# A change to a kernel

A Trainium2 kernel in raw Bass. Each change is traced through the code before it is run; then its result is given, and at the end why.

## The inputs

From the reference program:

~~~python
D_MODEL = 1024
BATCH = 1
SEQ = 512
DEPTH = 1
DEC_BATCH = 8
DEC_SEQ = 4
PAST_LEN = 2048
PAGE_SIZE = 128
HEAD_DIM = 64
POOL_WINDOWS = (2, 4, 8, 16)
POOL_GROUP = D_MODEL // 16
POOL_WIDTH = POOL_GROUP * len(POOL_WINDOWS)
POOL_BUF = max(POOL_WINDOWS) - 1
NSA_HEADS = D_MODEL // 128
NSA_KV_HEADS = 2
NSA_HPG = NSA_HEADS // NSA_KV_HEADS
NSA_WIDTH = NSA_HEADS * HEAD_DIM
KV_WIDTH = 2 * NSA_KV_HEADS * HEAD_DIM
CMP_BLOCK = 32
CMP_STRIDE = 16
SLC_BLOCK = 64
SLC_TOPK = 16
WINDOW = 512
SEL_Q_BLOCK = 32
WIN_Q_BLOCK = 128
MEM_TOKENS = 256
MEM_HEADS = 4
MEM_WIDTH = MEM_HEADS * HEAD_DIM
NUM_BUCKETS = 32
MAX_DISTANCE = 128
N_EXPERTS = 32
TOP_K = 4
D_FF = D_MODEL
SWIGLU_ALPHA = 1.702
SWIGLU_LIMIT = 7.0
MOE_BLOCK = 64
N_BRANCH = 3
EPS = 1e-6
IN_SPLITS = (POOL_WIDTH, NSA_WIDTH, MEM_WIDTH, KV_WIDTH, KV_WIDTH, KV_WIDTH, 3 * NSA_HEADS, N_BRANCH * D_MODEL)
D_IN = sum(IN_SPLITS)
SCALE = HEAD_DIM ** -0.5
kernel_name = "hybrid_pool_nsa_memxattn_moe_step"
~~~

The reference program's inputs, by name, type and shape:

~~~text
x_prompt: float32 [1, 512, 1024]
x_sample: float32 [8, 4, 1024]
cache_cmp_kv: float32 [1, 160, 128, 2, 2, 64]
cache_slc_kv: float32 [1, 160, 128, 2, 2, 64]
cache_win_kv: float32 [1, 8, 512, 2, 2, 64]
cache_mem_kv: float32 [1, 8, 256, 2, 4, 64]
state_pool: float32 [1, 8, 15, 256]
page_table: int32 [8, 16]
mem_prompt: float32 [1, 256, 1024]
rel_bias: float32 [32, 8]
norm1_g: float32 [1, 1024]
w_in: float32 [1, 1024, 4888]
nsa_qk_norm: float32 [1, 4, 64]
mem_qk_norm: float32 [1, 2, 64]
cmp_w: float32 [1, 2, 32, 64, 64]
cmp_pe: float32 [1, 2, 32, 64]
pool_w: float32 [1, 4, 64, 64]
pool_scale: float32 [1, 256]
mem_norm_g: float32 [1, 1024]
w_mem_kv: float32 [1, 1024, 512]
w_up_pool: float32 [1, 256, 1024]
w_up_nsa: float32 [1, 512, 1024]
w_up_mem: float32 [1, 256, 1024]
w_out: float32 [1, 1024, 1024]
norm2_g: float32 [1, 1024]
router_w: float32 [1, 1024, 32]
router_b: float32 [1, 32]
w_gu: float32 [1, 32, 1024, 2048]
b_gu: float32 [1, 32, 2048]
w_down: float32 [1, 32, 1024, 1024]
b_down: float32 [1, 32, 1024]
~~~

## The kernel

This version passes the check below. Parts that the changes do not touch are left out, as marked.

~~~python
import math
from contextlib import ExitStack
import numpy as np
import concourse.bass as bass
from concourse import mybir
F32 = mybir.dt.float32
BF16 = mybir.dt.bfloat16
I32 = mybir.dt.int32
U32 = mybir.dt.uint32
ALU = mybir.AluOpType
ACT = mybir.ActivationFunctionType
AX = mybir.AxisListType.X
D = 1024
NP_TOK = 512
NS = 8
TS = 4
NTOK = NP_TOK + NS * TS
NT = 5
ROWS = [128, 128, 128, 128, 32]
KD = D // 128
HD = 64
NH = 8
MH = 4
MEM = 256
EPS = 1e-6
NEG = -1e30
PAST = 2048
PAGE = 128
SUB = 16
NSUB = PAST // SUB
NCMP_S = NSUB - 1
NCMP_P = NP_TOK // SUB - 1
SHIFTS = NCMP_P + 8 * (NP_TOK // 128 - 1)
ROWF = SUB * 256
WTOK = 1560
NE = 32
BIASL = 640
CMPL = 1024
QSCALE = HD ** -0.5
HALF = NTOK // 2
TOPK = 4
SLOTS = 96
# ... lines 43 to 53 stand in the diff
def shape_constants():
    def bucket(dist):
        n = np.maximum(dist, 0)
        nf = np.maximum(n, 1).astype(np.float32)
        large = 16 + (np.log(nf / np.float32(16)) / np.float32(math.log(8.0)) * np.float32(16)).astype(np.int32)
        return np.where(n < 16, n, np.minimum(large, 31))
    def onehot(dist, rows):
        out = np.zeros((rows,) + dist.shape, np.float32)
        b = bucket(dist)
        for r in range(32):
            out[r] = (b == r)
        if rows > 32:
            out[:32] *= (dist >= 0)
            out[32] = (dist < 0)
        return out
    c = {}
    c["c_ident"] = np.eye(128, dtype=np.float32)
    c["c_before"] = np.triu(np.ones((128, 128), np.float32), 1)
    for name, dist in (("c_dist_desc", 511 - np.arange(BIASL)), ("c_dist_asc", np.arange(CMPL) - 511)):
        o = onehot(dist, 33)
        o = np.concatenate([o[:32], o[:32], o[:32], o[32:]], 0)
        c[name] = (o.view(np.uint32) >> 16).astype(np.uint16).view(np.int32)
    t = np.arange(TS)[:, None]
    col = np.arange(PAST)
    slc_key = (col % 128) * SUB + col // 128
    win_key = (np.arange(512) % 128) * 4 + np.arange(512) // 128
    tables = {
        "c_oh_slc": PAST + t - slc_key[None],
        "c_oh_win": 512 + t - win_key[None],
        "c_oh_cmp": PAST + t - (np.arange(NCMP_S)[None] * 16 + 31),
    }
    for name, dist in tables.items():
        o = onehot(dist, 32)
        c[name] = np.ascontiguousarray(o.transpose(1, 0, 2).reshape(128, -1))
    c["c_mask_win"] = np.ascontiguousarray(np.tile(
        np.where(512 + t - win_key[None] < 512, 0.0, NEG).astype(np.float32), (32, 1)))
    new = np.zeros((TS, 32, 32), np.float32)
    cols_t = np.arange(32) % TS
    for tt in range(TS):
        new[tt] = onehot(np.maximum(tt - cols_t, 0), 32)
    c["c_oh_new"] = new.reshape(128, 32)
    mask = np.zeros((128, 2, 32), np.float32)
# ... lines 96 to 125 left out
def lay_out(a):
    f = {}
    f["x_all"] = np.concatenate([a["x_prompt"][0], a["x_sample"].reshape(NS * TS, D)], 0)
# ... lines 129 to 131 left out
    q = w[:, q0:qm0].reshape(D, 2, 4, HD).transpose(0, 2, 1, 3).reshape(D, 512)
    gn = w[:, gn0:gb0].reshape(D, 3, 2, 4).transpose(0, 3, 2, 1).reshape(D, 24)
# ... lines 134 to 156 left out
    nsa = a["w_up_nsa"][0].reshape(2, 4, HD, D).transpose(1, 0, 2, 3).reshape(512, D)
# ... lines 158 to 162 left out
    f["w_gu"] = a["w_gu"][0].reshape(NE, 4, KD, 32, 2 * D).transpose(0, 1, 3, 2, 4).reshape(NE, 128, KD, 2 * D)
    f["b_gu"] = a["b_gu"][0]
    f["w_down"] = a["w_down"][0].reshape(NE, 4, KD, 32, D).transpose(0, 1, 3, 2, 4).reshape(NE, 128, KD, D)
# ... lines 166 to 171 left out
    f["state_pool"] = a["state_pool"][0]
    f["pages"] = np.repeat(np.asarray(a["page_table"]).T, PAGE // SUB, axis=0)
    return {k: np.ascontiguousarray(v) for k, v in f.items()}
OUTPUTS = {
    "y_prompt": (1, 512, 1024), "y_sample": (8, 4, 1024), "new_cmp_p": (1, 1, 512, 2, 2, 64),
    "new_slc_p": (1, 1, 512, 2, 2, 64), "new_win_p": (1, 1, 512, 2, 2, 64), "new_mem_p": (1, 1, 256, 2, 4, 64),
    "new_pool_p": (1, 1, 15, 256), "new_cmp_s": (1, 8, 4, 2, 2, 64), "new_slc_s": (1, 8, 4, 2, 2, 64),
    "new_win_s": (1, 8, 512, 2, 2, 64), "new_pool_s": (1, 8, 15, 256),
}
def build_program(nc, i, o, stop_after=99):
    ctx = ExitStack()
    with ctx:
        of_phase = []
        def sem(name):
            of_phase.append(nc.alloc_semaphore(name=name))
            return of_phase[-1]
        def lasting(name):
            return nc.alloc_semaphore(name=name)
        def phase_over():
            nc.clear_and_free_semaphores(list(of_phase))
            nc.all_engine_barrier()
            of_phase.clear()
        def scratch(name, shape, dt=F32):
            return nc.dram_tensor(name, shape, dt, kind="Internal").ap()
        arena = ctx.enter_context(nc.sbuf_tensor("arena", [128, 53000], F32))
        psum = ctx.enter_context(nc.psum_tensor("psum", [128, 8, 512], F32))
        cursor = [0]
        def take(*dims, dt=F32):
            n = int(np.prod(dims))
            words = n if dt in (F32, I32, U32) else -(-n // 2)
            at = arena[:, cursor[0]:cursor[0] + words]
            cursor[0] += words + words % 2
            assert cursor[0] <= 53000, cursor[0]
            if dt != F32:
                at = at.bitcast(dt)[:, 0:n]
            if len(dims) == 1:
                return at
            names = "abcd"[:len(dims)]
            return at.rearrange(f"p ({' '.join(names)}) -> p {' '.join(names)}",
                                **{n_: d_ for n_, d_ in zip(names, dims)})
        def bank(b, n=1):
# ... lines 213 to 219 stand in the diff
        cols = take(6)
        iota32 = take(32)
        sumsq, root, rinv = take(8), take(8), take(8)
        eps = take(1)
        rel_parts = take(8, dt=BF16)
        rel_rest, rel_part = take(8), take(8)
        moe_base = cursor[0]
        bias_cmp_p = arena[:, 53000 - 8 * SHIFTS:53000].rearrange("p (h m) -> p h m", h=8)
        w_gb_at = 53000 - 8 * SHIFTS - 6 * KD * 128
        hT = take(KD, NTOK)
        gates = take(NT, 24)
        oT_at = cursor[0]
        oT_nsa = take(4, NTOK)
        oT_mem = take(2, NTOK)
        oT_pool = take(2, NTOK)
        tail_base = cursor[0]
        qT = take(4, NTOK)
        qmT = take(2, NTOK)
        ksT = take(NTOK)
        kwT = take(NTOK)
        kmT = take(2, MEM)
        v_slc = take(NT, 128)
        v_win = take(NT, 128)
        zm = take(2, 512)
        kcT = take(NS + 1, 128)
        v_cmp = take(NS + 1, 128)
        phase_base = cursor[0]
        mT = take(KD, MEM)
        w_tok = take(KD, WTOK)
        w_mem = take(KD, 512)
        w_u_at = cursor[0]
        w_u = take(KD, 256)
        mem = take(2, D)
        xn = take(2, D)
        zt = arena[:, oT_at:oT_at + 2 * WTOK].rearrange("p (b n) -> p b n", b=2)
        zsq = take(D)
        gain_rows = take(1408)
        ss16, rt16, ri16 = take(16), take(16), take(16)
        desc_b = take(BIASL // 2, dt=I32).bitcast(BF16)
        asc_b = take(CMPL // 2, dt=I32).bitcast(BF16)
        rel97 = take(8, 128, dt=BF16)
        assert cursor[0] <= 53000 - 8 * SHIFTS
        mem_at, zsq_at, gain_at = 44454, 48550, 49574
        at_words = [mem_at + BIASL * h for h in range(6)] + [zsq_at + 256, gain_at]
        table = [arena[:, a:a + BIASL] for a in at_words]
        scr_desc = scratch("scr_desc", [8, 128 * BIASL])
        cursor[0] = phase_base
# ... lines 267 to 274 left out
        dT = take(2, NTOK)
# ... lines 276 to 280 left out
        early_base = cursor[0]
# ... lines 282 to 285 left out
        early_end = cursor[0]
# ... lines 287 to 338 left out
        rows_of = lambda n: ROWS[n] if n < NT else 128
# ... lines 340 to 342 left out
        tok_rows = lambda ap, n: ap[128 * n:128 * n + ROWS[n]]
# ... lines 344 to 369 left out
        with nc.Block() as block:
            @block.sync
            def _(sp):
# ... lines 373 to 396 left out
                for n in range(NT):
                    r = ROWS[n]
# ... lines 399 to 440 left out
            def _(act):
# ... lines 442 to 444 left out
                for n in range(7):
# ... lines 446 to 448 left out
                    act.activation(root[0:r, n:n + 1], sumsq[0:r, n:n + 1], ACT.Sqrt, bias=eps[0:r],
                                   scale=1.0 / D).then_inc(s_root, 1)
                def evacuate(n):
                    r = ROWS[n]
# ... lines 453 to 466 left out
                def heads_out(n):
                    r = ROWS[n]
# ... lines 469 to 481 left out
                for n in range(NT):
# ... lines 483 to 485 left out
                    act.activation(gates[0:ROWS[n], n], zt[0:ROWS[n], n % 2, 1536:WTOK], ACT.Sigmoid).then_inc(s_gn, 1)
# ... lines 487 to 527 left out
            def _(dve):
# ... lines 529 to 548 left out
                def head_norm(n):
                    r = rows_of(n)
                    heads = 16 if n < NT else 4
                    z = zt[0:r, n % 2, 0:D] if n < NT else zm[:, n - NT, 0:256]
                    g = gain_rows[0:r, 0:D] if n < NT else gain_rows[0:r, D:D + 256]
# ... lines 554 to 616 left out
            def _(pool):
                pool.wait_ge(s_rel, 48)
                bf16_parts(linked(pool, s_rp, [0]), pool, rel_parts, rel_rest, rel_part)
                for n in range(NT + 2):
# ... lines 621 to 625 left out
                    if n < NT:
                        pool.wait_ge(s_ze, 4 * n + 2)
                        z = zt[0:r, n % 2, 0:D]
# ... lines 629 to 641 left out
            def _(pe):
# ... lines 643 to 673 left out
                def heads(n):
                    pe.wait_ge(s_zn, n + 1)
                    if n < NT:
                        r = ROWS[n]
# ... lines 678 to 751 left out
        cursor[0] = phase_base + 16
# ... lines 753 to 759 left out
        assert cursor[0] <= early_base
        p2_end = cursor[0]
        cursor[0] = phase_base + 16
# ... lines 763 to 767 left out
        cursor[0] = max(cursor[0], p2_end)
# ... lines 769 to 786 left out
        assert cursor[0] <= early_base
        cursor[0] = early_base
        bias_slc = take(PAST)
        pT_wn = take(128)
        cursor[0] = early_end - 2 * ROWF
# ... lines 792 to 794 left out
        assert cursor[0] <= 53000 - 8 * SHIFTS
# ... lines 796 to 812 left out
        scr_hT = scratch("scr_hT", [128, KD * NTOK])
# ... lines 814 to 820 left out
        gate_scratch = scratch("gate_scratch", [NS * NH * TS, 3])
# ... lines 822 to 842 left out
        with nc.Block() as block:
# ... lines 844 to 950 left out
            def _(pe):
# ... lines 952 to 982 left out
                def blocks(s):
# ... lines 984 to 1001 left out
                for s in range(NS + 1):
                    tokens(s, 0)
                    if s:
                        blocks(s - 1)
# ... lines 1006 to 1010 left out
                blocks(NS)
# ... lines 1012 to 1025 left out
        C, M, S, W_ = range(4)
# ... lines 1027 to 1514 left out
        cursor[0] = phase_base
# ... lines 1516 to 1522 left out
        assert cursor[0] <= w_gb_at
        cursor[0] = w_gb_at
# ... lines 1525 to 1542 left out
        def turn_at(slot):
            return turns.index(slot) if slot in turns else None
        tile_no = lambda n: n if GROUPS_P[n][0] == MEMB else TILES + (n - TILES) // 3
        def done_tile(slot):
            j = turn_at(slot)
# ... lines 1548 to 1566 left out
        with nc.Block() as block:
            @block.sync
            def _(sp):
# ... lines 1570 to 1574 left out
                for n in range(NT):
                    sp.dma_start(x[0:ROWS[n], n], i["x_all"][128 * n:128 * n + ROWS[n]]).then_inc(s_x_again, 16)
# ... lines 1577 to 1598 left out
            def _(act):
# ... lines 1600 to 1636 left out
                for slot in range(SLOTS_P):
                    if (j := turn_at(slot)) is not None:
                        turned(j)
                    if (n := done_tile(slot - 2)) is not None:
                        finish(n)
                    if slot < len(q_steps):
                        exponentials(slot)
            @block.vector
            def _(dve):
# ... lines 1646 to 1708 left out
                for slot in range(SLOTS_P):
                    if (j := turn_at(slot)) is not None:
                        turned(j)
                    if slot < len(q_steps):
                        scores_of(slot, 0)
                    if 0 <= slot - 1 < len(q_steps):
                        scales(slot - 1)
                    if slot < len(q_steps):
                        scores_of(slot, 1)
            @block.tensor
            def _(pe):
# ... lines 1720 to 1791 left out
                for slot in range(SLOTS_P):
                    if (j := turn_at(slot)) is not None:
                        turn(j)
                    if slot < len(q_steps):
                        queries(slot)
                    if (j := turn_at(slot - 1)) is not None:
                        values(j)
        phase_over()
        cursor[0] = 50512
        g4 = take(NT, TOPK)
        slot_from = take(NBLK + 1, GROUPS_E, dt=U32)
        slot_row = take(NBLK + 1, GROUPS_E, dt=U32)
        slot_gate = take(NBLK + 1, GROUPS_E)
        e_row = take(NBLK + 2, dt=I32)
        n_used = take(2, dt=I32)
        e_match = take(NBLK + 1, dt=BF16)
        b_parts = take(2048, dt=BF16)
        hot_gate = take(NT, TOPK, NE)
        assert cursor[0] <= 53000
        cursor[0] = tail_base
        w_up = take(KD, D)
        w_out = take(KD, D)
        mixT = take(KD, NTOK)
        sig = take(2, NTOK)
        prod = take(2, NTOK)
        top = cursor[0]
        cursor[0] = tail_base
        x2n = take(2, D)
        sq2 = take(D)
        hT2 = take(2, KD, 128)
        bg = take(2048)
        g2_row = take(D)
        assert cursor[0] <= tail_base + KD * D
        cursor[0] = top
        router_w = take(KD, NE)
        router_b = take(NE)
        before = take(128)
        before_b, ones_b = take(128, dt=BF16), take(128, dt=BF16)
        iota128 = take(128)
        token1 = take(NT, TOPK)
        at_least = take(NE)
        logit = take(NT, NE)
        best = take(NT, 8)
        best_i = take(NT, 8, dt=U32)
        best_f = take(NT, TOPK)
        eg = take(NT, TOPK)
        eg_sum = take(NT)
        mask = take(NT, NE, dt=BF16)
        cnt_i = take(NE, dt=I32)
        nblk, ends, base_ = take(NE), take(NE), take(NE)
        comb = take(NT, NE)
        pos_f = take(NT * TOPK)
        slot_i, blk_i = take(NT * TOPK, dt=I32), take(NT * TOPK, dt=I32)
        slot_f, blk_f = take(NT, TOPK), take(NT, TOPK)
        hot_slot = take(2, TOPK, SLOTS)
        hot_blk = take(2, TOPK, 2, NBLK + 1)
        is_pad = take(NBLK + 1)
        over_f = take(NT, TOPK)
        spread = take(GROUPS_E, 128)
        slot_pair = take(2, NBLK + 1)
        eb = take(2)
        ebw = take(128)
        bf_r = take(2048)
        routing_base = cursor[0]
        hot = take(NT, TOPK, NE)
        hot_any = take(NT, TOPK, NE)
        gmat = take(NT, NE)
        gmT = take(NTOK)
# ... lines 1860 to 1869 stand in the diff
        cursor[0] = tail_base + 2 * KD * D + KD * NTOK
        xg = take(GROUPS_E, 256)
        cursor[0] = cursor_after
        def weights(e, t):
            if t < GU_PARTS:
                k = RING_W // 2048
                return i["w_gu"][e, :, k * t:k * t + k].rearrange("e p k n -> (e p) (k n)")
            k = RING_W // D
            t -= GU_PARTS
            return i["w_down"][e, :, k * t:k * t + k].rearrange("e p k n -> (e p) (k n)")
        g_wu, g_wo = sem("g_wu"), sem("g_wo")
        g_rc = sem("g_rc")
        g_g2 = sem("g_g2")
        g_xz = sem("g_xz")
        r_g4, r_gm = sem("r_g4"), sem("r_gm")
        r_gmt, r_gme = sem("r_gmt"), sem("r_gme")
        g_pp = sem("g_pp")
        g_sg = sem("g_sg")
        g_pr = sem("g_pr")
        g_mx = sem("g_mx")
        x_p = sem("x_p")
        x_a = sem("x_a")
        x_sq, x_rt = sem("x_sq"), sem("x_rt")
        x_n = sem("x_n")
        x_st = [sem(f"x_st{n}") for n in range(2)]
        x_tp, x_te = sem("x_tp"), sem("x_te")
        x_lg, x_le = sem("x_lg"), sem("x_le")
        r_mx, r_ex, r_mk, r_cnt, r_rank, r_hs, r_hu, r_eb, r_ebp, r_bg, r_bp = (
            sem("r_" + n) for n in ("mx", "ex", "mk", "cnt", "rank", "hs", "hu", "eb", "ebp", "bg", "bp"))
        r_sp, r_sq = sem("r_sp"), sem("r_sq")
        s_d5 = sem("s_d5")
        UPK = [(0, 2), (2, 6), (6, 8)]
        oT_of = lambda k: oT_pool[:, k] if k < 2 else oT_nsa[:, k - 2] if k < 6 else oT_mem[:, k - 6]
        two = lambda ap: ap.rearrange("p (h n) -> p h n", h=2)
        with nc.Block() as block:
            @block.sync
            def _(sp):
                sp.dma_start(w_up, i["w_up"].rearrange("(k p) n -> p k n", p=128)).then_inc(g_wu, 16)
                for u in range(6, 24):
                    sp.wait_ge(g_pp, u - 5)
                    sp.dma_start(w_gb[:, u % 6], i["w_gb"][u // 3, u % 3].rearrange("p (k n) -> p k n", k=KD)
# ... lines 1911 to 1926 left out
                for n in range(NT):
# ... lines 1928 to 1933 left out
                    sp.dma_start(scr_h[128 * n:128 * n + ROWS[n]], x2n[0:ROWS[n], n % 2]).then_inc(x_st[n % 2], 16)
# ... lines 1935 to 1952 left out
            def _(act):
# ... lines 1954 to 1959 left out
                for n in range(NT):
                    r = ROWS[n]
# ... lines 1962 to 1966 left out
                    act.activation(root[0:r, n:n + 1], sumsq[0:r, n:n + 1], ACT.Sqrt, bias=eps[0:r], scale=1.0 / D
# ... lines 1968 to 1970 left out
                for n, (cols_n, b) in enumerate(((512, 2), (NTOK - 512, 3))):
# ... lines 1972 to 1974 left out
            def _(dve):
# ... lines 1976 to 1989 left out
                def residual(n):
                    r = ROWS[n]
# ... lines 1992 to 1995 left out
                def norm2(n):
                    r = ROWS[n]
# ... lines 1998 to 2006 left out
                def to_hT2(n):
                    r = ROWS[n]
# ... lines 2009 to 2022 left out
                for n in range(NT):
# ... lines 2024 to 2028 left out
                    dve.tensor_tensor(logit[0:ROWS[n], n], bank(6)[0:ROWS[n], 0:NE], router_b[0:ROWS[n]], ALU.add
# ... lines 2030 to 2058 left out
                link(dve.tensor_scalar(ebw[0:NBLK + 1, 0:NE], ends[0:NBLK + 1], cols[0:NBLK + 1, 0:1], None, ALU.is_le))
                link(dve.tensor_reduce(eb[0:NBLK + 1, 0:1], ebw[0:NBLK + 1, 0:NE], AX, ALU.add))
                link(dve.tensor_scalar(eb[0:NBLK + 1, 0:1], eb[0:NBLK + 1, 0:1], float(NE - 1), None, ALU.min))
                dve.tensor_copy(ebw[0:NBLK + 1], eb[0:NBLK + 1, 0:1].to_broadcast([NBLK + 1, 128])).then_inc(r_eb, 1)
# ... lines 2063 to 2081 left out
                for n in range(NT):
                    r, s = ROWS[n], n % 2
# ... lines 2084 to 2086 left out
                    link(dve.tensor_tensor(hot_blk[0:r, s, :, 1], iota128[0:r, 0:NBLK + 1].unsqueeze(1).to_broadcast([r, TOPK, NBLK + 1]),
                                           wide(blk_f[0:r, n], NBLK + 1), ALU.is_equal))
                    dve.tensor_tensor(hot_slot[0:r, s], iota128[0:r, 0:SLOTS].unsqueeze(1).to_broadcast([r, TOPK, SLOTS]),
                                      wide(slot_f[0:r, n], SLOTS), ALU.is_equal)
                    link(dve.tensor_tensor(hot_blk[0:r, s, :, 0], hot_blk[0:r, s, :, 1], wide(token1[0:r, n], NBLK + 1), ALU.mult))
                    dve.tensor_tensor(hot_blk[0:r, s, :, 1], hot_blk[0:r, s, :, 1], wide(g4[0:r, n], NBLK + 1), ALU.mult
                                      ).then_inc(r_hs, 1)
                dve.wait_ge(r_ebp, 1)
                link(dve.tensor_copy(e_row[:, 0:NBLK], bank(6)[:, 64:64 + NBLK]))
                link(dve.tensor_scalar(e_match, bank(6)[:, 64:65 + NBLK], cols[:, 2:3], None, ALU.is_equal))
                dve.wait_ge(r_hu, NT)
                slots = bank(7)[0:SLOTS, 128:129 + NBLK]
                pair = slot_pair[0:SLOTS]
                link(dve.tensor_scalar(is_pad[0:SLOTS], slots, 0.0, FAR + 1.0, ALU.is_equal, ALU.mult))
                dve.tensor_copy(pair[:, 1], bank(7)[0:SLOTS, 129 + NBLK:130 + 2 * NBLK])
                dve.scalar_tensor_tensor(pair[:, 0], slots, -1.0, is_pad[0:SLOTS], ALU.add, ALU.add).then_inc(r_sp, 1)
                dve.wait_ge(r_sq, 1)
                wide_rows = bank(0)[:, 0:GROUPS_E * 2 * (NBLK + 1)].rearrange("p (g v b) -> p v b g", g=GROUPS_E, v=2)
# ... lines 2105 to 2108 left out
            def _(pe):
# ... lines 2110 to 2131 left out
                def mix_out(n):
                    r = ROWS[n]
# ... lines 2134 to 2140 left out
                def router(n):
                    r, s = ROWS[n], n % 2
# ... lines 2143 to 2150 left out
                def logits(n):
                    r, s = ROWS[n], n % 2
# ... lines 2153 to 2168 left out
                for n in range(NT):
                    mm = pe.matmul(bank(4)[:, 0:NE], ones_b[0:ROWS[n]], mask[0:ROWS[n], n], start=(n == 0), stop=(n == NT - 1))
                mm.then_inc(r_cnt, 1)
                for n in range(NT):
                    for m in range(n + 1):
                        w = before_b[0:ROWS[m]] if m == n else ones_b
                        mm = pe.matmul(bank(5)[:, 32 * n:32 * n + 32], w, mask[0:ROWS[m], m], start=(m == 0), stop=(m == n))
                mm.then_inc(r_rank, 1)
                pe.wait_ge(r_eb, 1)
                pe.matmul(bank(6)[:, 64:65 + NBLK], ebw[0:NBLK + 1], ident[0:NBLK + 1, 0:NBLK + 1], start=True, stop=True
                          ).then_inc(r_ebp, 1)
                pe.wait_ge(r_gm, 3)
                for n in range(NT):
                    r = ROWS[n]
# ... lines 2183 to 2185 left out
                        mm.then_inc(r_gmt, 1)
                for n in range(NT):
                    r = ROWS[n]
                    pe.wait_ge(r_hs, n + 1)
                    for k in range(TOPK):
                        mm = pe.matmul(bank(7)[0:SLOTS, 128:130 + 2 * NBLK], hot_slot[0:r, n % 2, k],
                                       hot_blk[0:r, n % 2, k].rearrange("p v b -> p (v b)"),
                                       start=(n == k == 0), stop=(n == NT - 1 and k == TOPK - 1))
                    mm.then_inc(r_hu, 1)
                pe.wait_ge(r_sp, 1)
                for g in range(GROUPS_E):
                    mm = pe.matmul(bank(0)[:, 2 * (NBLK + 1) * g:2 * (NBLK + 1) * (g + 1)], spread[0:SLOTS, g],
                                   slot_pair[0:SLOTS].rearrange("p v b -> p (v b)"), start=True, stop=True)
                mm.then_inc(r_sq, 1)
        phase_over()
        cursor[0] = tail_base + 2 * KD * D + KD * NTOK + GROUPS_E * 256
        row_from, row_to = take(4, dt=U32), take(4, dt=U32)
        xgT = take(GROUPS_E, 256)
        bias_of = take(32, dt=BF16)
        gate_c = take(GROUPS_E, 256)
        up_c = take(GROUPS_E, 256)
        act_h = take(GROUPS_E, 256)
        actT = take(GROUPS_E, 256)
        y_rows = take(GROUPS_E, 256)
        cur_gate = take(4)
        assert cursor[0] <= routing_base
        G = GROUPS_E
        e_ix = sem("e_ix")
        e_g = sem("e_g")
        e_xT = sem("e_xT")
        e_bs = sem("e_bs")
        e_use = sem("e_use")
        e_gu = sem("e_gu")
        e_c = sem("e_c")
        e_sg = sem("e_sg")
        e_d = sem("e_d")
        e_a = sem("e_a")
        e_aT = sem("e_aT")
        e_y = sem("e_y")
        e_ir = sem("e_ir")
        e_yc = sem("e_yc")
# ... lines 2227 to 2234 stand in the diff
        y_add = sem("y_add")
# ... lines 2236 to 2249 stand in the diff
        turn_of = lambda u, t: (PER_BLOCK * u + t) // WRING
        def used(eng):
            return eng.value_load(n_used[0:1, 0:1], min_val=1, max_val=NBLK)
        h_quarters = scr_h.rearrange("t (j n) -> (t j) n", j=4)
        y_quarters = y_of.rearrange("k t (j n) -> (k t j) n", j=4)
        def gu_bank(g):
            return bank(g)
        def dn_half(g):
            return bank(3 + g)[:, 0:256]
        with nc.Block() as block:
            @block.sync
            def _(sp):
                blocks = used(sp)
                sp.wait_ge(e_sent, 1)
                with sp.Fori(0, NBLK // UNROLL) as i3:
                    for u in range(UNROLL):
                        with sp.If(UNROLL * i3 + (u + 1) < blocks):
                            e = sp.value_load(e_row[0:1, bass.ds(UNROLL * i3 + (u + 1), 1)], min_val=0, max_val=NE - 1)
                            for t in range(PER_BLOCK):
                                slot = slot_of(u + 1, t)
                                was, last = divmod(PER_BLOCK * (u + 1) + t - WRING, PER_BLOCK)
                                if last == GU_PARTS - 1:
                                    sp.wait_ge(e_gu, UNROLL * G * i3 + (G * (was + 1) + G))
                                elif last == PER_BLOCK - 1:
# ... lines 2274 to 2288 stand in the diff
                    r = ROWS[n]
                    sp.dma_start(four(n)[0:r, 0:2], y_of[0:2, 128 * n:128 * n + r].rearrange("k t n -> t k n")
                                 ).then_inc(y_lo[n], 16)
                    sp.dma_start(four(n)[0:r, 2:4], y_of[2:4, 128 * n:128 * n + r].rearrange("k t n -> t k n")
                                 ).then_inc(y_hi[n], 16)
                for m, n in enumerate(ORDER):
                    r = ROWS[n]
                    sp.wait_ge(y_done, m + 1)
                    sp.dma_start(out_p[128 * n:128 * n + 128] if r == 128 else out_s, x_end(n)[0:r]).then_inc(p_out, 16)
                sp.wait_ge(p_out, 16 * NT)
            @block.gpsimd
            def _(pool):
                def gather(b):
                    pool.tensor_copy(row_from[:, 0:G].unsqueeze(1), slot_from[:, bass.ds(b, 1)]).then_inc(e_ix, 1)
                    pool.wait_ge(e_ix, b + 1)
                    for g in range(G):
                        pool.sem_inc(e_sent, 1)
                        pool.indirect_dma_start(xg[:, g], None, h_quarters, bass.IndirectOffsetOnAxis(row_from[:, g:g + 1], 0),
                                                bounds_check=4 * NTOK - 1, oob_is_err=False).then_inc(e_g, 16)
                blocks = used(pool)
                gather(0)
                with pool.Fori(0, NBLK // 9) as nine:
                    with pool.If(9 * nine < blocks):
                        with pool.Fori(0, 9) as one:
                            b = 9 * nine + one
                            with pool.If(b < blocks):
                                pool.wait_ge(e_xT, b + 1)
                                gather(b + 1)
                                pool.tensor_copy(cur_gate[:, 0:G].unsqueeze(1), slot_gate[:, bass.ds(b, 1)]).then_inc(e_ir, 1)
                                pool.tensor_copy(row_to[:, 0:G].unsqueeze(1), slot_row[:, bass.ds(b, 1)]).then_inc(e_ir, 1)
                                pool.wait_ge(e_ir, 2 * b + 2)
                                for g in range(G):
                                    pool.wait_ge(e_yc, G * b + G + g + 1)
                                    pool.sem_inc(e_sent, 1)
                                    pool.indirect_dma_start(y_quarters, bass.IndirectOffsetOnAxis(row_to[:, g:g + 1], 0),
                                                            y_rows[:, g], None, bounds_check=4 * 1024 * TOPK - 1, oob_is_err=False
                                                            ).then_inc(e_out[g], 16)
                                for g in range(G):
                                    pool.wait_ge(e_out[g], 16 * b + 16)
                            with pool.Else():
                                pool.nop()
                    with pool.Else():
                        pool.nop()
                pool.wait_ge(e_g, blocks * (16 * G) + 16 * G)
                for m, n in enumerate(ORDER[:-1]):
                    r = ROWS[n]
                    pool.wait_ge(y_hi[n], 16)
                    pool.tensor_tensor(four(n)[0:r, 2], four(n)[0:r, 2], four(n)[0:r, 3], ALU.add).then_inc(y_pair, 1)
# ... lines 2337 to 2345 stand in the diff
                        with act.Fori(0, 9) as one:
                            b = 9 * nine + one
                            with act.If(b < blocks):
                                for g in range(G):
                                    act.wait_ge(e_c, 2 * G * b + 2 * g + 1)
                                    act.activation(act_h[:, g], gate_c[:, g], ACT.Sigmoid, scale=ALPHA).then_inc(e_sg, 1)
                                act.wait_ge(e_ir, 2 * b + 2)
                                for g in range(G):
                                    act.wait_ge(e_y, G * b + G + g + 1)
                                    act.activation(y_rows[:, g], dn_half(g), ACT.Copy, scale=cur_gate[:, g:g + 1]).then_inc(e_yc, 1)
                                act.nop()
                            with act.Else():
                                act.nop()
                    with act.Else():
                        act.nop()
            @block.vector
            def _(dve):
                def to_xgT(b):
                    dve.wait_ge(e_g, 16 * G * b + 16 * G)
                    dve.transpose(xgT.rearrange("p g n -> p (g n)"), xg.rearrange("p g n -> p (g n)")).then_inc(e_xT, 1)
                    dve.tensor_copy(bias_of[0:96], e_match[0:96, bass.ds(b, 1)].to_broadcast([96, 32])).then_inc(e_bs, 1)
                for n in range(NT):
                    if n == 3:
                        to_xgT(0)
                    for h in range(2):
                        r = ROWS[n]
                        dve.wait_ge(p_bd, 2 * n + h + 1)
                        sl = x[0:r, n, 512 * h:512 * h + 512]
                        dve.tensor_tensor(sl, bank((2 * n + h) % 8)[0:r], sl, ALU.add).then_inc(p_be, 1)
                blocks = used(dve)
                with dve.Fori(0, NBLK // 9) as nine:
                    with dve.If(9 * nine < blocks):
                        with dve.Fori(0, 9) as one:
                            b = 9 * nine + one
                            with dve.If(b < blocks):
                                for g in range(G):
                                    dve.wait_ge(e_gu, G * b + G + g + 1)
                                    dve.tensor_scalar(gate_c[:, g], gu_bank(g)[:, 0:256], LIMIT, None, ALU.min).then_inc(e_c, 1)
                                    dve.tensor_scalar(up_c[:, g], gu_bank(g)[:, 256:512], LIMIT, -LIMIT, ALU.min, ALU.max).then_inc(e_c, 1)
                                    dve.wait_ge(e_c, 2 * G * b + 2 * g + 2)
                                    dve.scalar_tensor_tensor(up_c[:, g], up_c[:, g], 1.0, gate_c[:, g], ALU.add, ALU.mult
                                                             ).then_inc(e_d, 1)
                                    dve.wait_ge(e_d, G * b + g + 1)
                                    dve.wait_ge(e_sg, G * b + g + 1)
                                    dve.tensor_tensor(act_h[:, g], act_h[:, g], up_c[:, g], ALU.mult).then_inc(e_a, 1)
                                    dve.wait_ge(e_a, G * b + g + 1)
                                    if g == 0:
                                        dve.wait_ge(e_y, G * b + G)
                                    dve.transpose(actT[:, g], act_h[:, g]).then_inc(e_aT, 1)
                                to_xgT(b + 1)
                                dve.nop()
                            with dve.Else():
# ... lines 2398 to 2404 stand in the diff
                    dve.wait_ge(y_lo[n], 16)
                    for k in range(2):
                        link(dve.tensor_tensor(x_end(n)[0:r], x_end(n)[0:r], four(n)[0:r, k], ALU.add))
                    if m < NT - 1:
                        dve.wait_ge(y_pair, m + 1)
                    else:
                        dve.wait_ge(y_hi[n], 16)
                        link(dve.tensor_tensor(x_end(n)[0:r], x_end(n)[0:r], four(n)[0:r, 3], ALU.add))
                    dve.tensor_tensor(x_end(n)[0:r], x_end(n)[0:r], four(n)[0:r, 2], ALU.add).then_inc(y_done, 1)
            @block.tensor
            def _(pe):
                def into(g, k, slot, part):
                    for j in range(4):
                        mm = pe.matmul(gu_bank(g)[32 * j:32 * j + 32].rearrange("p (h n) -> p h n", h=2),
                                       xgT[:, g, 32 * k:32 * k + 32], gu_w(slot)[:, part, :, 256 * j:256 * j + 256],
                                       start=False, stop=(k == KD - 1), tile_position=(0, 32 * j))
                    return mm
                def down(b, g, i3, u):
                    pe.wait_ge(e_aT, G * b + g + 1)
                    pe.wait_ge(e_yc, G * b + g + 1)
                    for t in range(GU_PARTS, PER_BLOCK):
                        slot = slot_of(u, t)
                        if g == 0:
                            pe.wait_ge(e_in[slot], 16 * (UNROLL * PER_BLOCK // WRING) * i3 + (16 * turn_of(u, t) + 16))
                        for part in range(DN_K):
                            k = DN_K * (t - GU_PARTS) + part
                            for j in range(4):
                                mm = pe.matmul(dn_half(g)[32 * j:32 * j + 32], actT[:, g, 32 * k:32 * k + 32],
                                               dn_w(slot)[:, part, 256 * j:256 * j + 256], start=(k == 0), stop=(k == KD - 1),
                                               tile_position=(0, 32 * j))
                        if g == G - 1 and t < PER_BLOCK - 1:
                            mm.then_inc(e_use, 1)
                    mm.then_inc(e_y, 1)
                for n in range(NT):
                    for h in range(2):
                        r = ROWS[n]
                        if n == NT - 1:
                            pe.wait_ge(p_be, h + 1)
                        pe.matmul(bank((2 * n + h) % 8)[0:r], gmT[0:32, 128 * n:128 * n + r],
                                  b_down[0:32, 512 * h:512 * h + 512], start=True, stop=True).then_inc(p_bd, 1)
                pe.sem_inc(e_use, USES)
# ... lines 2446 to 2454 stand in the diff
                                with pe.If(b < blocks):
                                    pe.wait_ge(e_xT, b + 1)
                                    pe.wait_ge(e_bs, b + 1)
                                    if u == 0:
                                        pe.wait_ge(p_be, 2 * NT)
                                    for g in range(G):
                                        for j in range(4):
                                            pe.matmul(gu_bank(g)[32 * j:32 * j + 32].rearrange("p (h n) -> p h n", h=2), bias_of[0:96],
                                                      b_parts[0:96].rearrange("p (h n) -> p h n", h=2)[:, :, 256 * j:256 * j + 256],
                                                      start=True, stop=False, tile_position=(0, 32 * j))
                                    for t in range(GU_PARTS):
                                        slot = slot_of(u, t)
                                        pe.wait_ge(e_in[slot], 16 * (UNROLL * PER_BLOCK // WRING) * i3 + (16 * turn_of(u, t) + 16))
                                        for g in range(G):
                                            for part in range(GU_K):
                                                mm = into(g, GU_K * t + part, slot, part)
                                            if t == GU_PARTS - 1:
                                                mm.then_inc(e_gu, 1)
                                        if t < GU_PARTS - 1:
                                            mm.then_inc(e_use, 1)
                                    for g in range(G):
                                        down(b, g, i3, u)
                                    pe.nop()
                                with pe.Else():
                                    pe.nop()
                    with pe.Else():
                        pe.nop()
def kernel(**inputs):
    import concourse.bacc as bacc
    from concourse.bass_utils import run_bass_kernel_spmd
    arrays = lay_out({k: np.asarray(v) for k, v in inputs.items()})
    arrays.update(shape_constants())
    nc = bacc.Bacc("TRN2", target_bir_lowering=False, num_devices=1)
    ins = {k: nc.dram_tensor(f"in_{k}", v.shape, mybir.dt.from_np(v.dtype), kind="ExternalInput").ap()
           for k, v in arrays.items()}
    outs = {k: nc.dram_tensor(f"out_{k}", shape, F32, kind="ExternalOutput").ap() for k, shape in OUTPUTS.items()}
    build_program(nc, ins, outs)
    done = run_bass_kernel_spmd(nc, [{f"in_{k}": v for k, v in arrays.items()}], core_ids=[0])
    return tuple(done.results[0][f"out_{k}"] for k in OUTPUTS)
~~~

## The check

Each version is built for the chip and then run in the instruction-level simulator with its race detector on. The run must end, and the outputs must be finite and agree with the reference within bounds. A version can fail by a data race, a semaphore race, a deadlock, NaN or inf, wrong values, a read of memory that it has not written, or a refusal by the build. The simulator fills memory that was never written with NaN and refuses most reads of bytes that still belong to an earlier tile.

## Change 1, to the kernel above

~~~diff
--- before.py
+++ after.py
@@ -43,11 +43,11 @@
 GROUPS_E = SLOTS // 32
 OVER = -(-NTOK // SLOTS) - 1
 NBLK = (NTOK * TOPK - NE) // SLOTS + NE
-RING_W = 4096
+RING_W = 2048
 PER_BLOCK = 3 * KD * D // RING_W
 GU_PARTS = 2 * KD * D // RING_W
-WRING = 36864 // RING_W
-UNROLL = 3
+WRING = 24576 // RING_W
+UNROLL = 1
 FAR = 5096.0
 ALPHA = 1.702
 LIMIT = 7.0
@@ -213,7 +213,6 @@
             return psum[:, b] if n == 1 else psum[:, b:b + n]
         ident = take(128)
         ones = take(128)
-        x_at = cursor[0]
         x = take(NT, D)
         gain_cols = take(26)
         g1c, gmc, g2c, psc = (gain_cols[:, 8 * n:min(8 * n + 8, 26)] for n in range(4))
@@ -1860,10 +1859,9 @@
         b_down = take(D)
         assert cursor[0] <= w_gb_at, cursor[0]
         scr_h = scratch("scr_h", [NTOK, D])
-        scr_x = scratch("scr_x", [NTOK, D])
         y_of = scratch("y_of", [TOPK, 1024, D])
         ring_at = [oT_at - 120 - KD * NTOK, oT_at - 120 - KD * NTOK + 4096, w_gb_at, tail_base + KD * D,
-                   tail_base + KD * D + 4096, tail_base + 2 * KD * D, tail_base, tail_base + 4096, x_at]
+                   tail_base + KD * D + 4096, tail_base + 2 * KD * D]
         ring = [arena[:, at + o:at + o + RING_W] for at in ring_at[:WRING * RING_W // 4096] for o in range(0, 4096, RING_W)]
         e_in = [lasting(f"e_in{n}") for n in range(WRING)]
         cursor_after = cursor[0]
@@ -2227,8 +2225,6 @@
         e_out = [sem(f"e_out{g}") for g in range(G)]
         e_sent = sem("e_sent")
         p_bd, p_be = sem("p_bd"), sem("p_be")
-        p_x = sem("p_x")
-        y_x = sem("y_x")
         y_lo = [sem(f"y_lo{n}") for n in range(NT)]
         y_hi = [sem(f"y_hi{n}") for n in range(NT)]
         y_pair = sem("y_pair")
@@ -2236,14 +2232,13 @@
         y_done = sem("y_done")
         p_out = sem("p_out")
         USES = PER_BLOCK - 2
-        PE_ONLY = (mybir.EngineType.PE,)
         ORDER = [NT - 1] + list(range(NT - 1))
         GU_K = RING_W // 2048
         DN_K = RING_W // D
         gu_w = lambda slot: ring[slot].rearrange("p (k h n) -> p k h n", k=GU_K, h=2)
         dn_w = lambda slot: ring[slot].rearrange("p (k n) -> p k n", k=DN_K)
         four = lambda n: arena[:, ring_at[n]:ring_at[n] + 4096].rearrange("p (k n) -> p k n", k=TOPK)
-        x_end = lambda n: arena[:, ring_at[5 + n // 4] + D * (n % 4):ring_at[5 + n // 4] + D * (n % 4) + D]
+        x_end = lambda n: x[:, n]
         out_p = o["y_prompt"][0]
         out_s = o["y_sample"].rearrange("s t d -> (s t) d")
         slot_of = lambda u, t: (PER_BLOCK * u + t) % WRING
@@ -2274,15 +2269,10 @@
                                     sp.wait_ge(e_y, UNROLL * G * i3 + (G * (was + 1) + G))
                                 else:
                                     sp.wait_ge(e_use, UNROLL * USES * i3 + (USES * (was + 1) + last + 1 - (last >= GU_PARTS)))
-                                if u == 0 and slot * RING_W // 4096 == 8:
-                                    sp.wait_ge(p_x, 16 * NT)
                                 sp.dma_start(ring[slot], weights(bass.ds(e, 1), t)).then_inc(e_in[slot], 16)
                             sp.nop()
                         with sp.Else():
                             sp.nop()
-                sp.wait_ge(e_y, blocks * G + G)
-                for n in ORDER:
-                    sp.dma_start(x_end(n)[0:ROWS[n]], scr_x[128 * n:128 * n + ROWS[n]]).then_inc(y_x, 16)
                 for g in range(G):
                     sp.wait_ge(e_out[g], blocks * 16)
                 for n in ORDER:
@@ -2337,9 +2327,6 @@
             @block.scalar
             def _(act):
                 act.sem_inc(e_yc, G)
-                for n in range(NT):
-                    act.wait_ge(p_be, 2 * n + 2)
-                    act.dma_start(scr_x[128 * n:128 * n + ROWS[n]], x[0:ROWS[n], n]).then_inc(p_x, 16)
                 blocks = used(act)
                 with act.Fori(0, NBLK // 9) as nine:
                     with act.If(9 * nine < blocks):
@@ -2398,7 +2385,6 @@
                                 dve.nop()
                     with dve.Else():
                         dve.nop()
-                dve.wait_ge(y_x, 16 * NT)
                 link = linked(dve, y_add, [0])
                 for m, n in enumerate(ORDER):
                     r = ROWS[n]
@@ -2446,9 +2432,9 @@
                 pe.sem_inc(e_gu, G)
                 pe.sem_inc(e_y, G)
                 blocks = used(pe)
-                with nc.Fori(0, NBLK // 9, engines=PE_ONLY, hint_back_edge=True) as nine:
+                with pe.Fori(0, NBLK // 9) as nine:
                     with pe.If(9 * nine < blocks):
-                        with nc.Fori(0, 9 // UNROLL, engines=PE_ONLY, hint_back_edge=True) as three:
+                        with pe.Fori(0, 9 // UNROLL) as three:
                             i3 = (9 // UNROLL) * nine + three
                             for u in range(UNROLL):
                                 b = UNROLL * i3 + u
~~~

### Trace

1. The diff, in order.
 - Constants: `RING_W` 4096 to 2048, `WRING` 9 to 12, `UNROLL` 3 to 1.
 - `x_at` goes.
 - `scr_x` goes, and `ring_at` keeps its first six regions.
 - Semaphores `p_x` and `y_x` go.
 - `PE_ONLY` goes, and `x_end(n)` becomes `x[:, n]`.
 - Sync loses the `p_x` wait, the final `e_y` wait and the `scr_x` reloads.
 - Scalar loses the `p_be` waits and the `scr_x` stores.
 - Vector loses its `y_x` wait.
 - The tensor loops become `pe.Fori`.

2. Derived numbers. `PER_BLOCK` = 24576/2048 = 12, `GU_PARTS` = 16384/2048 = 8, `WRING` = 12, `USES` = 10, `GU_K` = 1, `DN_K` = 2. `GROUPS_E` = 3. `NBLK` = 2144//96 + 32 = 54, so 54//9 = 6 outer trips and 9//1 = 9 inner ones. `i3 = 9 * nine + three` runs 0 to 53 and `b = i3`, the same range as Vector, Scalar and gpsimd.

3. Shapes. `weights(e, t)` for t = 0..7 takes k = 1, one 2048-word row. For t = 8..11, k = 2 and t - 8 = 0..3 select rows 0:2 to 6:8, again 2048 words. `gu_w` views 1x2x1024 and `dn_w` views 2x1024, both 2048. In `into`, part is 0 and k = t covers 0..7, with `stop` at 7. In `down`, k = 2(t-8)+part covers 0..7, with `start` at 0. Every contraction slice is used once.

4. Ring addresses. `ring_at[:12 * 2048 // 4096]` takes six regions, each split at offsets 0 and 2048, giving 12 slots. Block 0 formerly filled slots 0..5 over the same six regions, so its bytes are in the same order. The last region starts at `tail_base + 2*KD*D` and is 4096 long, while `xg` starts 4352 above it. No overlap appears. The initial fill stands in left-out lines, so its loop and guards cannot be checked here.

5. Does each reload wait for the right user? `slot_of(1, t)` = (12+t)%12 = t, and `divmod(12 + t - 12, 12)` gives was 0, last t. For i3 = 0, t = 0 the wait is `e_use` >= 10+0+1 = 11. The tensor engine starts with 10 and adds one after t = 0, so 11 means exactly that slot was read. t = 6 waits 17, the seventh use. t = 7 waits `e_gu` >= 3+3 = 6: initial 3 plus three groups.

6. For t = 8 the wait is 10+9-1 = 18. `down` for g = 2 increments after t = 8, the eighth use, when groups 0 and 1 have also read it. t = 10 waits 20, the tenth. t = 11 waits `e_y` >= 6, meaning all three groups of block 0. For i3 = 20, t = 0 gives 200+11 = 211, against 10+20*10+1 = 211. For i3 = 52, t = 10 gives 520+20 = 540, against 10+52*10+10 = 540. For i3 = 53 the guard 54 < blocks is false. The counts agree.

7. Arrival side. The tensor engine waits `e_in[slot]` >= `16 * (12 // 12) * i3 + 16`, as `turn_of(0, t)` = 0. Block 0 needs 16, block 1 needs 32, block 53 needs 864. Each slot gets one load per block, issued only after the former block's use, so two loads never share a count in flight. The Trainium skill's DMA page warns that two DMAs in flight on one semaphore can satisfy a wait early; steps 5 and 6 exclude this.

8. Can a full-size ring with no spare slot lock up? Sync in trip b waits only on tensor progress in block b. That progress needs `e_in` of block b, loaded in trip b-1 (for block 0 before the loop), plus `p_be`, `e_xT`, `e_bs`, `e_aT` and `e_yc`. These come from Vector and Scalar, which in turn wait on gpsimd; none of the three waits on Sync inside the loop. The prefetch is thinner, but no cycle forms.

9. `x` now stays in place. Does anything overwrite it? Its only ring use was the ninth region, which is gone. `four(n)` uses regions 0..4, away from `x`. The removed reload and its `p_x` guard belonged to that ninth region alone.

10. Vector writes `x` at the start with `.then_inc(p_be, 1)` and reads it at the end, while its `y_x` wait has gone. The Trainium skill's VectorE page says a same-engine read-after-write is not made safe by the drain. Is there another path? The tensor engine waits `p_be` >= `2 * NT` = 10 when `u == 0`, now every block. Its `e_gu` increments follow, and Vector waits `e_gu` >= 4 in block 0. `used` gives at least one block, so all ten writes are ordered before the end reads.

11. Removed `e_y` wait before `four(n)` is loaded over the ring. Who guards those bytes? Sync still waits `e_out[g]` >= `blocks * 16` for all g. The last scatter of g follows `e_yc` >= G*b+G+g+1, whose Scalar copy follows `e_y` >= G*b+G+g+1. That increment sits on the last matmul of g. For g = 2 it implies all ring reads are over, and the tensor engine had already waited for every weight load. The path is closed through three engines.

12. Scalar without its stores enters the loop sooner. Its first write, `act_h`, waits `e_c` >= 1. Its read of `dn_half(g)` waits `e_y` >= 4, behind the tensor engine's `p_be` wait, so the bias sums in banks 3..5 were already evacuated. Its removed reads of `x` also remove a hazard.

13. End sums. `link` orders the in-place adds on `x[:, n]`, `y_lo` and `y_hi` guard the operands, and the store waits `y_done`. No printed line still names `y_x`, `p_x`, `scr_x`, `x_at` or `PE_ONLY`. `pe.Fori` has the form of the other engines' loops. `e_row` index stays at most 54 of 56 words. Three ring semaphores are added and two of the phase's are removed; left-out code prevents a full total, but growth is small.

14. Weighing. The riskiest access is the load of `four(n)` over ring regions without the `e_y` wait, closed by `sp.wait_ge(e_out[g], blocks * 16)`. Next is Vector's late read of `x`, closed by the `e_gu` chain. The remaining doubt is the unseen block-0 fill, whose waits might assume six parts. The printed lines forecast a pass.

Verdict before the run: it passes the check (chance of passing: 86 in 100).

### Result

The version passed the check. It also gave the right result on a Trainium2 chip.

## Why change 1 passed

A near version failed with a data race:

~~~text
RaceCondition: Single-core race (core 0)
READ(scr_x) without proper synchronization with prior op WRITE(scr_x) that updates p_x to 80, but this READ only waited on p_x >= 0 since its last clear or decrement (18 increments before that are not counted). Both are SDMA packets (numbered per (queue, engine) ring, over the whole run, in the order their producers registered them): prior is packets on HWDGE queue of Activation (qActDynamicHW) engines 0,1,2,3,4,5,6,7,8,9,10,11,12,13,14,15 (#4 on engine 0); current is packets on HWDGE queue of SP (qSPDynamicHW) engines 0,1,2,3,4,5,6,7,8,9,10,11,12,13,14,15 (#554 on engine 0): different DMA que [cut]
[cut]
~~~

From that version to this one (the hunks that bear on the fault; 2 others are left out):

~~~diff
--- before.py
+++ after.py
@@ -1861,8 +1860,7 @@
         assert cursor[0] <= w_gb_at, cursor[0]
         scr_h = scratch("scr_h", [NTOK, D])
-        scr_x = scratch("scr_x", [NTOK, D])
         y_of = scratch("y_of", [TOPK, 1024, D])
         ring_at = [oT_at - 120 - KD * NTOK, oT_at - 120 - KD * NTOK + 4096, w_gb_at, tail_base + KD * D,
-                   tail_base + KD * D + 4096, tail_base + 2 * KD * D, tail_base, tail_base + 4096, x_at]
+                   tail_base + KD * D + 4096, tail_base + 2 * KD * D]
         ring = [arena[:, at + o:at + o + RING_W] for at in ring_at[:WRING * RING_W // 4096] for o in range(0, 4096, RING_W)]
         e_in = [lasting(f"e_in{n}") for n in range(WRING)]
@@ -2228,6 +2226,4 @@
         e_sent = sem("e_sent")
         p_bd, p_be = sem("p_bd"), sem("p_be")
-        p_x = sem("p_x")
-        y_x = sem("y_x")
         y_lo = [sem(f"y_lo{n}") for n in range(NT)]
         y_hi = [sem(f"y_hi{n}") for n in range(NT)]
@@ -2243,5 +2239,5 @@
         dn_w = lambda slot: ring[slot].rearrange("p (k n) -> p k n", k=DN_K)
         four = lambda n: arena[:, ring_at[n]:ring_at[n] + 4096].rearrange("p (k n) -> p k n", k=TOPK)
-        x_end = lambda n: arena[:, ring_at[5 + n // 4] + D * (n % 4):ring_at[5 + n // 4] + D * (n % 4) + D]
+        x_end = lambda n: x[:, n]
         out_p = o["y_prompt"][0]
         out_s = o["y_sample"].rearrange("s t d -> (s t) d")
@@ -2274,13 +2270,8 @@
                                 else:
                                     sp.wait_ge(e_use, UNROLL * USES * i3 + (USES * (was + 1) + last + 1 - (last >= GU_PARTS)))
-                                if u == 0 and slot * RING_W // 4096 == 8:
-                                    sp.wait_ge(p_x, 16 * NT)
                                 sp.dma_start(ring[slot], weights(bass.ds(e, 1), t)).then_inc(e_in[slot], 16)
                             sp.nop()
                         with sp.Else():
                             sp.nop()
-                sp.wait_ge(e_y, blocks * G + G)
-                for n in ORDER:
-                    sp.dma_start(x_end(n)[0:ROWS[n]], scr_x[128 * n:128 * n + ROWS[n]]).then_inc(y_x, 16)
                 for g in range(G):
                     sp.wait_ge(e_out[g], blocks * 16)
@@ -2337,7 +2328,4 @@
             def _(act):
                 act.sem_inc(e_yc, G)
-                for n in range(NT):
-                    act.wait_ge(p_be, 2 * n + 2)
-                    act.dma_start(scr_x[128 * n:128 * n + ROWS[n]], x[0:ROWS[n], n]).then_inc(p_x, 16)
                 blocks = used(act)
                 with act.Fori(0, NBLK // 9) as nine:
~~~

The easiest place to break was the residual `x` once the ring no longer reaches it. Here `x_end = lambda n: x[:, n]`, so the expert bias sums stay in SBUF. Vector's late read is ordered by `pe.wait_ge(p_be, 2 * NT)` on the tensor engine, then by Vector's own `e_gu` waits. The `four(n)` loads over ring bytes are ordered by `sp.wait_ge(e_out[g], blocks * 16)`, which follows `e_yc` and `e_y`.

The near version kept the DRAM round trip: Activation stored `x` to `scr_x` with `.then_inc(p_x, 16)`, and SP reloaded it. The only `p_x` wait stood under `slot * RING_W // 4096 == 8`. With 12 slots of 2048 words that expression reaches at most 11 * 2048 // 4096 = 5, so the wait is never emitted. The message says this: the write takes `p_x` to 80 = 16 * 5, the read waited on `p_x >= 0`. In the kernel before the change, block 1 loads slot (6 + 2) % 9 = 8 at t = 2, the wait is emitted for 80, and the later reload on SP inherits it.

The deciding rule, from the message and the DMA page, is that a DMA reading what another wrote must be ordered after that DMA's completion, for which the page gives a wait on its completion semaphore. Here both DMAs and `scr_x` are gone.

The trace in hindsight. The forecast was right. Steps 9 to 11 decided it: `x` stays in place, `p_be` then `e_gu` orders Vector's read, and `e_out` orders the `four(n)` loads.

Step 9 is false in "its `p_x` guard belonged to that ninth region alone": the same wait for 80 also ordered the `scr_x` stores before SP's reload, as the near run shows.

The ring counts in steps 5 to 7 recount correctly: 11, 17, 18, 20, 211, 540 and 864.

Steps 4 and 14 left the block 0 fill open because its lines are left out, and step 13 could not total the semaphores; the pass settles both for this build and input. The simulator pass alone would settle nothing for the chip, but the chip run also gave the right result.

To carry over. When a ring's slot count or width changes, evaluate every build-time condition that names a slot number and list all accesses its wait ordered, including DRAM reloads later on the same queue. If the wait can no longer be emitted, check that the transfers it ordered are gone too or are ordered by another wait.
